# A change to a kernel

A Trainium2 kernel in Tile for eight cores. Each change is traced through the code before it is run; then its result is given, and at the end why.

## The inputs

From the reference program:

~~~python
D_MODEL = 1024
BATCH = 1
SEQ = 256
DEPTH = 2
N_MIXERS = 2
N_HEADS = 16
HEAD_DIM = D_MODEL // N_HEADS
MOBA_BLOCK = 256
MOBA_TOPK = 3
Q_CHUNK = 64
CONV_WIDTH = 31
D_FF = 2816
N_SUB = 3
N_ATTN = (DEPTH + 1) // 2
N_CONV = DEPTH // 2
EPS = 1e-6
kernel_name = "moba_conformer_conv_hybrid_adaln"
_drawn_inputs = setup_float32
def setup_float32(seed: int = 0) -> dict:
    key = jax.random.key(0)
    ks = jax.random.split(key, 24)
    D = D_MODEL
    nrm = lambda k, shape, fan_in: jax.random.normal(k, shape, jnp.float32) * (fan_in ** -0.5)
    small = lambda k, shape, s: jax.random.normal(k, shape, jnp.float32) * s
    return {
        "x": jax.random.normal(ks[0], (BATCH, SEQ, D), jnp.float32),
        "c": jax.random.normal(ks[1], (BATCH, D), jnp.float32),
        "norm_g": 1.0 + small(ks[2], (DEPTH, N_SUB, D), 0.02),
        "ada_w": nrm(ks[3], (DEPTH, D, N_SUB * 3 * D), D),
        "ada_b": small(ks[4], (DEPTH, N_SUB * 3 * D), 0.02),
        "ffn_w_in": nrm(ks[5], (DEPTH, 2, D, 2 * D_FF), D),
        "ffn_w_out": nrm(ks[6], (DEPTH, 2, D_FF, D), D_FF),
        "attn_w_qkv": nrm(ks[7], (N_ATTN, D, 3 * N_HEADS * HEAD_DIM), D),
        "attn_g_q": 1.0 + small(ks[8], (N_ATTN, HEAD_DIM), 0.02),
        "attn_g_k": 1.0 + small(ks[9], (N_ATTN, HEAD_DIM), 0.02),
        "attn_w_o": nrm(ks[10], (N_ATTN, N_HEADS * HEAD_DIM, D), N_HEADS * HEAD_DIM),
        "conv_w_pw1": nrm(ks[11], (N_CONV, D, 2 * D), D),
        "conv_b_pw1": small(ks[12], (N_CONV, 2 * D), 0.02),
        "conv_w_dw": nrm(ks[13], (N_CONV, CONV_WIDTH, D), CONV_WIDTH),
        "conv_b_dw": small(ks[14], (N_CONV, D), 0.02),
        "conv_ln_g": 1.0 + small(ks[15], (N_CONV, D), 0.02),
        "conv_ln_b": small(ks[16], (N_CONV, D), 0.02),
        "conv_w_pw2": nrm(ks[17], (N_CONV, D, D), D),
        "conv_b_pw2": small(ks[18], (N_CONV, D), 0.02),
    }
def setup_float32(seed=0):
    import zlib
    import numpy as np
    out = dict(_drawn_inputs(seed))
    spreads = {}
    factors = {'norm_g': 3.196,
     'attn_g_q': 8.0,
     'attn_g_k': 8.0,
     'conv_b_pw1': 8.0,
     'conv_b_dw': 6.927,
     'conv_ln_g': 8.0,
     'conv_ln_b': 8.0,
     'conv_b_pw2': 5.934}
    for name, (base, spread) in spreads.items():
        noise = np.random.default_rng([zlib.crc32(name.encode()), seed]).standard_normal(out[name].shape)
        drawn = base * np.exp(spread * noise) if base else spread * noise
        out[name] = __import__('jax').numpy.asarray(drawn.astype(out[name].dtype))
    for name, factor in factors.items():
        out[name] = (out[name] * factor).astype(out[name].dtype)
    return out
def setup_inputs():
    return {k: jnp.asarray(v).astype(jnp.bfloat16) for k, v in setup_float32(0).items()}
~~~

## The kernel

This version passes the check below. Lines that stand in the diff are not repeated here, as marked.

~~~python
import numpy as np
import concourse.bass as bass
from concourse import mybir
BF = mybir.dt.bfloat16
HF = mybir.dt.float16
F32 = mybir.dt.float32
I32 = mybir.dt.int32
ALU = mybir.AluOpType
ACT = mybir.ActivationFunctionType
AX = mybir.AxisListType
# ... lines 11 to 18 stand in the diff
        "c": (None, ALL),
        "ada_w": (None, ALL, None),
        "ffn_w_out": (None, None, ALL, None),
        "attn_w_o": (None, ALL, None),
        "conv_w_pw2": (None, ALL, None),
        "conv_w_dw": (None, None, ALL),
        "conv_b_dw": (None, ALL),
    }
# ... lines 27 to 43 stand in the diff
    k = np.arange(256)[None, :]
    d = (k - 128 - q).astype(np.float32)
    d[d > 0] = -1e30
    slopes = np.array([2.0 ** (-8.0 * (h + 1) / 16) for h in range(16)], np.float32)
    sl = np.repeat(slopes.reshape(8, 1, 2), 128, axis=1).reshape(1024, 2)
    return d, np.ascontiguousarray(sl)
def kernel(tc, ins, outs):
    nc = tc.nc
    V, S, P, T = nc.vector, nc.scalar, nc.gpsimd, nc.tensor
    out = outs[0]
    dist_np, slope_np = alibi_tables()
    dist_d = nc.inline_tensor(dist_np, name="alibi_dist")
    slope_d = nc.inline_tensor(slope_np, name="alibi_slope")
    from contextlib import ExitStack
    with ExitStack() as st:
        W = st.enter_context(tc.sbuf_pool(name="wts", bufs=1))
        X = st.enter_context(tc.sbuf_pool(name="xch", bufs=1))
# ... lines 61 to 88 stand in the diff
            nc.sync.dma_start(out=x_raw[16 * h:16 * h + 16, :], in_=ins["x"][0, bass.ds(pid * 16 + 128 * h, 16), :])
        for i, nm in enumerate(("attn_g_q", "attn_g_k")):
            nc.sync.dma_start(out=st1[120 + i:121 + i, :].rearrange("o (u d) -> o u d", u=2),
                              in_=ins[nm][:, None, :].broadcast_to([1, 2, 64]))
        nc.sync.dma_start(out=st1[122:123, :], in_=ins["conv_b_dw"][:, :])
# ... lines 94 to 121 stand in the diff
        P.affine_select(out=ident[:], in_=ident[:], compare_op=ALU.not_equal, fill=1.0, base=0,
# ... lines 123 to 151 stand in the diff
        load_ada(3)
        load_wi(2)
        load_wo(2)
        load_ada(4)
        wp1 = W.tile([128, 8, 2, 128], BF, name="wp1")
# ... lines 157 to 200 stand in the diff
        identf = W.tile([128, 128], F32, name="identf")
        bg2 = W.tile([128, 1], F32, name="bg2")
        gqk = W.tile([128, 2], F32, name="gqk")
        bias = W.tile([128, 2, 256], F32, name="bias")
        diag = W.tile([128, 31, 128], HF, name="diag")
        ub = W.tile([128, 288], HF, name="ub")
        gb = W.tile([128, 8], F32, name="gb")
        def params1():
            p = ps_s()
            T.matmul(p[:, 0:125], st1[0:125, :], ident[0:125, 0:125], start=True, stop=True)
            S.copy(pst1[:, 0:125], p[:, 0:125])
            V.tensor_scalar(pst1[:, 72:120], pst1[:, 72:120], RS_C, None, ALU.mult)
        def params2():
            p = ps_s()
            T.matmul(p[:, 0:127], st2[0:127, :], ident[0:127, 0:127], start=True, stop=True)
            S.copy(pst2[:, 0:127], p[:, 0:127])
            V.tensor_scalar(pst2[:, 72:80], pst2[:, 72:80], RS_C, None, ALU.mult)
            V.tensor_scalar(pst2[:, 96:127], pst2[:, 96:127], 0.5, None, ALU.mult)
        def attn_prep():
            for hh in range(2):
                V.tensor_scalar(bias[:, hh, :], dist[:], slope[:, hh:hh + 1], -1.0, ALU.mult, ALU.mult)
            V.tensor_scalar(gqk[:, 0:1], pst1[:, 120:121], -0.125 * RS_C, None, ALU.mult)
            V.tensor_scalar(gqk[:, 1:2], pst1[:, 121:122], RS_C, None, ALU.mult)
        dn = [0]
        def mk_diag(n):
# ... lines 226 to 239 stand in the diff
                gt = W.tile([128, 8], F32, name=f"gt{j}")
                V.tensor_scalar(gt[:], m[:, 16:24], 0.5, None, ALU.mult)
                gate[j] = gt[:]
            if j == 4:
                V.tensor_tensor(gb[:], m[:, 16:24], pst2[:, 88:96], ALU.mult)
        def bc(a):
# ... lines 246 to 259 stand in the diff
            V.tensor_scalar(y[:].bitcast(I32), v.bitcast(I32), -0.5, RS_MAGIC, ALU.mult, ALU.add)
            V.tensor_tensor(a[:], y[:], y[:], ALU.mult)
            V.tensor_tensor(a[:], a[:], v, ALU.mult)
# ... lines 263 to 277 stand in the diff
            return xg
# ... lines 279 to 340 stand in the diff
        def attn(j, h):
            p = ps_up()
            sq = K.tile([128, 256], HF, name="qsq")
            for m in (1, 0):
# ... lines 345 to 351 stand in the diff
            vT = K.tile([128, 128], HF, name="vT")
            S.copy(vT[:], pvt[:, 0:128])
            pm = ps_s()
            T.matmul(pm[:], oner[:], epsr[:], start=True, stop=False)
            T.matmul(pm[:], hblk[:], sq[:], start=False, stop=True)
            pv = ps_s()
            T.matmul(pv[:, 0:128], vT[:], ident[:], start=True, stop=True)
            S.copy(vS[h][:], pv[:, 0:128])
            r = rsqrt(pm[:], [128, 256], "r4")
# ... lines 361 to 367 stand in the diff
            pe = K.tile([128, 2, 128 * nk], HF, name=f"pe{h}", bufs=1)
            sm = K.tile([128, 2], F32, name="sm")
            rs = K.tile([128, 2], F32, name="rs2")
            dg = K.tile([128, 2, 128], HF, name="dg")
            pcs = [ps_up(), ps_up()]
            for hh in range(2):
                for kb in range(nk):
                    T.matmul(pcs[hh][:, 128 * kb:128 * kb + 128], qT[64 * hh:64 * hh + 64, :], kT[kb][64 * hh:64 * hh + 64, :],
                             start=True, stop=True)
                V.tensor_tensor_reduce(sc[:, hh, :], pcs[hh][:, 0:128 * nk], bias[:, hh, 256 - 128 * nk:256], 1.0, 3e38,
                                       ALU.add, ALU.min, mn[:, hh:hh + 1])
                S.activation(pe[:, hh, :], sc[:, hh, :], ACT.Exp, scale=-1.0, bias=mn[:, hh:hh + 1], accum_out=sm[:, hh:hh + 1])
# ... lines 380 to 386 stand in the diff
                for kb in range(nk):
# ... lines 388 to 394 stand in the diff
                    T.matmul(po[64 * hh:64 * hh + 64, 0:128], vS[kb][:, 64 * hh:64 * hh + 64], pts[:, hh * nk + kb, :],
# ... lines 396 to 402 stand in the diff
            th = K.tile([128, 128], F32, name="cth")
            for m in (1, 0):
                for kt in range(8):
# ... lines 406 to 423 stand in the diff
            ps = ps_s()
            for r in range(8):
                T.matmul(ps[:, 0:16], ones[:], u[:, r, :], start=(r == 0), stop=(r == 7))
            mean = K.tile([128, 16], F32, name="mean")
            V.tensor_scalar(mean[:], ps[:, 0:16], 1.0 / 1024, None, ALU.mult)
            z = K.tile([128, 8, 16], F32, name="z")
            V.tensor_tensor(z[:], u[:], mean[:, None, :].broadcast_to([128, 8, 16]), ALU.subtract)
            m2 = K.tile([128, 16], F32, name="m2")
            V.tensor_tensor(m2[:], mean[:], mean[:], ALU.mult)
            pq = ps_s()
            for r in range(8):
                T.matmul(pq[:, 0:16], ones[:], sq[:, r, :], start=(r == 0), stop=(r == 7))
            var = K.tile([128, 16], F32, name="var")
            V.scalar_tensor_tensor(var[:], pq[:, 0:16], EPS, m2[:], ALU.add, ALU.subtract)
            V.tensor_tensor(z[:], z[:], bc(pst2[:, 72:80]), ALU.mult)
            r = rsqrt(var[:], [128, 16], "rs")
            V.tensor_tensor(z[:], z[:], r[:, None, :].broadcast_to([128, 8, 16]), ALU.mult)
            V.tensor_tensor(z[:], z[:], bc(pst2[:, 80:88]), ALU.add)
            tz = K.tile([128, 8, 16], F32, name="zth")
            S.activation(tz[:], z[:], ACT.Tanh, scale=0.5)
# ... lines 444 to 473 stand in the diff
                    yield from attn(j, h)
                elif j == 4:
                    yield from conv(j, h)
                else:
                    yield from ffn(j, (0, 0, 1, 2, 2, 3)[j], h)
                if j < 5:
                    yield from resid(j, h)
            yield from emit_out(h)
# ... lines 482 to 509 stand in the diff
~~~

## The check

Each version is built for the chip and then run in the instruction-level simulator with its race detector on. The run must end, and the outputs must be finite and agree with the reference within bounds. A version can fail by a data race, a semaphore race, a deadlock, NaN or inf, wrong values, a read of memory that it has not written, or a refusal by the build. The simulator fills memory that was never written with NaN and refuses most reads of bytes that still belong to an earlier tile. Tile gives a tile its slot at its first write; tiles of one tag take their slots in the order in which the code first writes them, while other ready work may be reordered; a deadlock over slots is found when the kernel is built.

## Change 1, to the kernel above

~~~diff
--- before.py
+++ after.py
@@ -11,8 +11,10 @@
 G = [list(range(8))]
 ALL = ("core_a", "core_b", "hbm")
 EPS = 1e-6
+EPS_HI, EPS_LO = 9.9837779998779296875e-07, 1e-6 - 9.9837779998779296875e-07
 RS_MAGIC, RS_M, RS_N, RS_C = float(0x5F3759DF), -3.334442, 4.997493, 0.37550926
 DEPTH = 3
+SLICE = 1.8
 MOD_GAP = (0, 8.0, 8.0, 8.0, 8.0, 8.0)
 def input_shard_spec():
     return {
@@ -27,17 +29,18 @@
 def merge(chains):
     ready = [t for t, _ in chains]
     gens = [g for _, g in chains]
+    urgent = [True] * len(gens)
     live = set(range(len(gens)))
-    free = 0.0
+    free, cur = 0.0, 0
     while live:
-        i = min(live, key=lambda k: (ready[k], k))
-        t = max(ready[i], free)
+        t = max(free, min(ready[k] for k in live))
+        i = min((k for k in live if ready[k] <= t), key=lambda k: (not urgent[k], k != cur, k))
         try:
-            pe, lat = gens[i].send(None)
+            pe, lat, urgent[i] = gens[i].send(None)
         except StopIteration:
             live.discard(i)
             continue
-        free = t + pe
+        free, cur = t + pe, i
         ready[i] = free + lat
 def alibi_tables():
     q = np.arange(128)[:, None]
@@ -61,28 +64,45 @@
         K = st.enter_context(tc.sbuf_pool(name="wrk", bufs=2))
         PS = st.enter_context(tc.psum_pool(name="ps", bufs=1))
         def ps_up():
-            return PS.tile([128, 512], F32, tag="up", bufs=4, name="ps_up")
+            return PS.tile([128, 512], F32, tag="up", bufs=3, name="ps_up")
         def ps_y():
-            return PS.tile([128, 512], F32, tag="y", bufs=2, name="ps_y")
+            return PS.tile([128, 256], F32, tag="y", bufs=3, name="ps_y")
         def ps_s():
             return PS.tile([128, 256], F32, tag="s", bufs=2, name="ps_s")
         c_raw = W.tile([128, 1], BF, name="c_raw")
         nc.scalar.dma_start(out=c_raw[:], in_=ins["c"][0, :].rearrange("(p o) -> p o", o=1))
         st1 = W.tile([128, 128], BF, name="st1")
         st2 = W.tile([128, 128], BF, name="st2")
-        nc.sync.dma_start(out=st1[0:72, :], in_=ins["ada_b"][0, :].rearrange("(r p) -> r p", p=128))
-        nc.sync.dma_start(out=st1[72:120, :], in_=ins["norm_g"].rearrange("l s (r p) -> (l s r) p", p=128))
         ada = []
+        bulk_q = []
+        chain = []
+        def bulk(out_, in_, us):
+            bulk_q.append((out_, in_, us))
+        def dep(d, on, why):
+            tc.add_manual_dep(d.ins, on.ins.name, mybir.DependencyInfo(
+                mybir.DependencyClass.Sync, mybir.DependencyReason.DATA), reason=why)
+        def bulk_go(us, after=None):
+            while bulk_q and us > 0:
+                out_, in_, t = bulk_q.pop(0)
+                us -= t
+                d = nc.sync.dma_start(out=out_, in_=in_)
+                if after is not None:
+                    dep(d, after, "behind the send")
+                elif len(chain) >= DEPTH:
+                    dep(d, chain[-DEPTH], "pace")
+                chain.append(d)
         def load_ada(j):
-            t = W.tile([128, 3072], BF, tag="ada", bufs=3, name="ada")
+            t = W.tile([128, 3072], BF, tag="ada", bufs=6, name="ada")
             src = ins["ada_w"][j // 3, :, (j % 3) * 3072:(j % 3) * 3072 + 3072]
             for v in range(3):
                 if j == 0:
-                    nc.scalar.dma_start(out=t[:, 1024 * v:1024 * v + 1024], in_=src[:, 1024 * v:1024 * v + 1024])
+                    nc.sync.dma_start(out=t[:, 1024 * v:1024 * v + 1024], in_=src[:, 1024 * v:1024 * v + 1024])
                 else:
-                    bulk(t[:, 1024 * v:1024 * v + 1024], src[:, 1024 * v:1024 * v + 1024])
+                    bulk(t[:, 1024 * v:1024 * v + 1024], src[:, 1024 * v:1024 * v + 1024], 0.77)
             ada.append(t)
         load_ada(0)
+        nc.scalar.dma_start(out=st1[0:72, :], in_=ins["ada_b"][0, :].rearrange("(r p) -> r p", p=128))
+        nc.scalar.dma_start(out=st1[72:120, :], in_=ins["norm_g"].rearrange("l s (r p) -> (l s r) p", p=128))
         pid = nc.sync.partition_id()
         x_raw = W.tile([32, 1024], BF, name="x_raw")
         for h in range(2):
@@ -94,28 +114,21 @@
         nc.sync.dma_start(out=st1[123:125, :],
                           in_=ins["conv_b_pw1"].rearrange("o (m f) -> (o m) f", m=2)[:, bass.ds(pid * 128, 128)])
         wi, wo = [], []
-        chain = []
-        def bulk(out_, in_):
-            d = nc.sync.dma_start(out=out_, in_=in_)
-            if len(chain) >= DEPTH:
-                tc.add_manual_dep(d.ins, chain[-DEPTH].ins.name,
-                                  mybir.DependencyInfo(mybir.DependencyClass.Sync, mybir.DependencyReason.DATA), reason="pace")
-            chain.append(d)
         def load_wi(n):
             l, w = n // 2, n % 2
-            t = W.tile([128, 8, 2, 352], BF, tag="wi", bufs=3, name=f"wi{n}")
+            t = W.tile([128, 8, 2, 352], BF, tag="wi", bufs=4, name=f"wi{n}")
             for kt in range(8):
                 src = ins["ffn_w_in"][l, w, kt * 128:(kt + 1) * 128, :].rearrange("p (two f) -> p two f", two=2)
-                bulk(t[:, kt], src[:, :, bass.ds(pid * 352, 352)])
+                bulk(t[:, kt], src[:, :, bass.ds(pid * 352, 352)], 0.52)
             wi.append(t)
         def load_wo(n):
             l, w = n // 2, n % 2
             t = W.tile([128, 3, 1024], BF, tag="wo", bufs=4, name=f"wo{n}")
             V.memset(t[0:32, 2, :], 0.0)
             src = ins["ffn_w_out"][l, w]
-            bulk(t[:, 0, :], src[0:128, :])
-            bulk(t[:, 1, :], src[128:256, :])
-            bulk(t[32:128, 2, :], src[256:352, :])
+            bulk(t[:, 0, :], src[0:128, :], 0.77)
+            bulk(t[:, 1, :], src[128:256, :], 0.77)
+            bulk(t[32:128, 2, :], src[256:352, :], 0.6)
             wo.append(t)
         ident = W.tile([128, 128], HF, name="ident")
         V.memset(ident[:], 0.0)
@@ -123,29 +136,33 @@
                         pattern=[[-1, 128]], channel_multiplier=1)
         ones = W.tile([128, 128], HF, name="ones")
         V.memset(ones[:], 1.0)
-        epsr = W.tile([1, 256], F32, name="epsr")
-        V.memset(epsr[:], EPS)
-        oner = W.tile([1, 128], F32, name="oner")
+        epsr = W.tile([2, 256], BF, name="epsr")
+        V.memset(epsr[:], EPS_LO)
+        V.memset(epsr[0:1, :], EPS_HI)
+        oner = W.tile([2, 128], BF, name="oner")
         V.memset(oner[:], 1.0)
-        load_wi(0)
-        load_ada(1)
-        load_wo(0)
-        nc.sync.dma_start(out=st2[0:72, :], in_=ins["ada_b"][1, :].rearrange("(r p) -> r p", p=128))
-        nc.sync.dma_start(out=st2[72:80, :], in_=ins["conv_ln_g"].rearrange("o (r p) -> (o r) p", p=128))
-        nc.sync.dma_start(out=st2[80:88, :], in_=ins["conv_ln_b"].rearrange("o (r p) -> (o r) p", p=128))
-        nc.sync.dma_start(out=st2[88:96, :], in_=ins["conv_b_pw2"].rearrange("o (r p) -> (o r) p", p=128))
-        nc.sync.dma_start(out=st2[96:127, :], in_=ins["conv_w_dw"][0])
+        warm = W.tile([128, 1], F32, name="warm")
+        S.activation(warm[:], ones[:, 0:1], ACT.Tanh)
         slope = W.tile([128, 2], F32, name="slope")
         nc.sync.dma_start(out=slope[:], in_=slope_d[bass.ds(pid * 128, 128), :])
+        load_wi(0)
+        load_wo(0)
+        load_ada(1)
+        dist = W.tile([128, 256], F32, name="dist")
+        bulk(dist[:], dist_d[:], 0.36)
+        bulk(st2[0:72, :], ins["ada_b"][1, :].rearrange("(r p) -> r p", p=128), 0.1)
+        bulk(st2[72:80, :], ins["conv_ln_g"].rearrange("o (r p) -> (o r) p", p=128), 0.05)
+        bulk(st2[80:88, :], ins["conv_ln_b"].rearrange("o (r p) -> (o r) p", p=128), 0.05)
+        bulk(st2[88:96, :], ins["conv_b_pw2"].rearrange("o (r p) -> (o r) p", p=128), 0.05)
+        bulk(st2[96:127, :], ins["conv_w_dw"][0], 0.1)
+        bulk_go(9.0)
         wqkv = W.tile([128, 8, 3, 128], BF, name="wqkv")
-        for k4 in range(4):
-            for m in range(3):
+        for m in (1, 0, 2):
+            for k4 in range(4):
                 src = ins["attn_w_qkv"][0, k4 * 256:(k4 + 1) * 256, :].rearrange("(kt p) f -> p kt f", p=128)
-                bulk(wqkv[:, 2 * k4:2 * k4 + 2, m, :], src[:, :, bass.ds(pid * 128 + m * 1024, 128)])
-        dist = W.tile([128, 256], F32, name="dist")
-        bulk(dist[:], dist_d[:])
+                bulk(wqkv[:, 2 * k4:2 * k4 + 2, m, :], src[:, :, bass.ds(pid * 128 + m * 1024, 128)], 0.36)
         wao = W.tile([128, 1024], BF, name="wao")
-        bulk(wao[:], ins["attn_w_o"][0])
+        bulk(wao[:], ins["attn_w_o"][0], 0.77)
         load_ada(2)
         load_wi(1)
         load_wo(1)
@@ -157,44 +174,46 @@
         for k2 in range(2):
             for m in range(2):
                 src = ins["conv_w_pw1"][0, k2 * 512:(k2 + 1) * 512, :].rearrange("(kt p) f -> p kt f", p=128)
-                bulk(wp1[:, 4 * k2:4 * k2 + 4, m, :], src[:, :, bass.ds(pid * 128 + m * 1024, 128)])
+                bulk(wp1[:, 4 * k2:4 * k2 + 4, m, :], src[:, :, bass.ds(pid * 128 + m * 1024, 128)], 0.72)
         wp2 = W.tile([128, 1024], BF, name="wp2")
-        bulk(wp2[:], ins["conv_w_pw2"][0])
+        bulk(wp2[:], ins["conv_w_pw2"][0], 0.77)
         load_ada(5)
         load_wi(3)
         load_wo(3)
-        rx_m = [X.tile([128, 8, 24], F32, name=f"rx_m{j}") for j in range(6)]
+        rx_m = [X.tile([128, 8, 24 if j else 16], F32, name=f"rx_m{j}") for j in range(6)]
         rx_h = [[X.tile([128, 8, 128], HF, name=f"rx_h{j}{h}") for h in range(2)] for j in range(6)]
         rx_y = [[X.tile([128, 8, 128], HF, name=f"rx_y{j}{h}") for h in range(2)] for j in range(6)]
         rx_c = [X.tile([128, 8, 16], HF, name=f"rx_c{h}") for h in range(2)]
         rx_z = [X.tile([128, 8, 16], HF, name=f"rx_z{h}") for h in range(2)]
         rx_o = [X.tile([128, 1024], BF, name=f"rx_o{h}") for h in range(2)]
-        shared = rx_m + sum(rx_h, []) + sum(rx_y, []) + rx_c + rx_z + rx_o
+        rx_g = X.tile([128, 8, 8], F32, name="rx_g")
+        shared = [rx_g] + rx_m + sum(rx_h, []) + sum(rx_y, []) + rx_c + rx_z + rx_o
         cc = st.enter_context(tc.collective(replica_groups=G, shared_outs=[t[:] for t in shared], sems=len(shared)))
         sem_of = {id(t): s for t, s in zip(shared, cc.sems)}
         EN = mybir.EngineType
         st.enter_context(tc.manual_schedule(engines={EN.PE, EN.Activation, EN.DVE, EN.Pool}))
-        def send(dst, src, **kw):
+        def send(dst, src, after=None, **kw):
             s = sem_of[id(dst)]
             inc = cc.remote_dma_broadcast_einops(dst[:], src, remote_sem=s, **kw)
             cc.wait_inc(s, inc, acquire=[dst[:]])
+            if after is not None:
+                bulk_go(SLICE, after)
         c_t = W.tile([128, 1], F32, name="c_t")
         S.activation(c_t[:], c_raw[:], ACT.Tanh, scale=0.5)
-        c_s = W.tile([128, 1], F32, name="c_s")
-        V.tensor_scalar(c_s[:], c_t[:], 0.5, 0.5, ALU.mult, ALU.add)
         c_f = W.tile([128, 1], F32, name="c_f")
-        V.tensor_tensor(c_f[:], c_s[:], c_raw[:], ALU.mult)
+        V.scalar_tensor_tensor(c_f[:], c_t[:], 1.0, c_raw[:], ALU.add, ALU.mult)
         c2 = W.tile([128, 2], HF, name="c2")
         V.tensor_copy(c2[:, 0:1], c_f[:])
         V.tensor_tensor(c2[:, 1:2], c_f[:], c2[:, 0:1], ALU.subtract)
         gp, shift, gate = [None] * 6, [None] * 6, [None] * 6
-        def mods_send(j):
+        def mods_send(j, lo=0, hi=24, dst=None):
             pm = ps_s()
-            for i in range(24):
-                T.matmul(pm[:, 2 * i:2 * i + 2], ada[j][:, 128 * i:128 * i + 128], c2[:], start=True, stop=True)
-            ms = K.tile([128, 24], F32, name="msend")
-            V.tensor_reduce(ms[:], pm[:, 0:48].rearrange("p (c two) -> p c two", two=2), AX.X, ALU.add)
-            send(rx_m[j], ms[:], repeat="R p f -> S p R f")
+            n = hi - lo
+            for i in range(n):
+                T.matmul(pm[:, 2 * i:2 * i + 2], ada[j][:, 128 * (lo + i):128 * (lo + i) + 128], c2[:], start=True, stop=True)
+            ms = K.tile([128, n], F32, name=f"msend{n}")
+            V.tensor_reduce(ms[:], pm[:, 0:2 * n].rearrange("p (c two) -> p c two", two=2), AX.X, ALU.add)
+            send(rx_m[j] if dst is None else dst, ms[:], repeat="R p f -> S p R f")
         pst1 = W.tile([128, 128], F32, name="pst1")
         pst2 = W.tile([128, 128], F32, name="pst2")
         hblk = W.tile([128, 128], HF, name="hblk")
@@ -226,14 +245,19 @@
             for t in range(dn[0], min(31, dn[0] + n)):
                 P.tensor_scalar(diag[:, t, :], ident[:], pst2[:, 96 + t:97 + t], None, ALU.mult)
             dn[0] += n
-        def mods_fin(j):
-            b = (pst1 if j < 3 else pst2)[:, 24 * (j % 3):24 * (j % 3) + 24]
-            m = W.tile([128, 24], F32, name=f"mod{j}")
-            V.tensor_reduce(m[:], rx_m[j][:].rearrange("p r c -> p c r"), AX.X, ALU.add)
-            V.tensor_tensor(m[:], m[:], b, ALU.add)
+        mod = [W.tile([128, 24], F32, name=f"mod{j}") for j in range(6)]
+        def mods_sum(j, rx, lo, hi):
+            b = (pst1 if j < 3 else pst2)[:, 24 * (j % 3) + lo:24 * (j % 3) + hi]
+            m = mod[j]
+            V.tensor_reduce(m[:, lo:hi], rx[:].rearrange("p r c -> p c r"), AX.X, ALU.add)
+            V.scalar_tensor_tensor(m[:, lo:hi], m[:, lo:hi], 0.5, b, ALU.mult, ALU.add)
+        def mods_pre(j):
+            m = mod[j]
             g = W.tile([128, 8], F32, name=f"gp{j}")
             V.scalar_tensor_tensor(g[:], m[:, 8:16], 1.0, pst1[:, 72 + 8 * j:80 + 8 * j], ALU.add, ALU.mult)
             gp[j], shift[j] = g, m[:, 0:8]
+        def mods_gate(j):
+            m = mod[j]
             if j == 1:
                 gate[j] = m[:, 16:24]
             else:
@@ -246,14 +270,13 @@
             return a[:, :, None].broadcast_to([128, 8, 16])
         def v3(t):
             return t.rearrange("p (k a) -> p k a", k=8)
-        xT = [W.tile([128, 128], F32, name=f"xT{h}") for h in range(2)]
+        xTT = W.tile([128, 256], F32, name="xT")
+        xT = [xTT[:, 128 * h:128 * h + 128] for h in range(2)]
         def load_xT():
             p = ps_s()
             for kt in range(8):
                 T.matmul(p[:, 32 * kt:32 * kt + 32], x_raw[:, 128 * kt:128 * kt + 128], ident[0:32, 0:32], start=True, stop=True)
-            pv = p[:].rearrange("p (k a) -> p k a", k=8)
-            for h in range(2):
-                V.tensor_copy(v3(xT[h][:]), pv[:, :, 16 * h:16 * h + 16])
+            V.tensor_copy(xTT[:].rearrange("p (h k a) -> p h k a", h=2, k=8), p[:].rearrange("p (k h a) -> p h k a", k=8, h=2))
         def rsqrt(v, shape, name):
             y = K.tile(shape, F32, name=name + "_y")
             a = K.tile(shape, F32, name=name + "_a")
@@ -263,15 +286,17 @@
             V.scalar_tensor_tensor(a[:], a[:], RS_M, a[:], ALU.add, ALU.mult)
             V.scalar_tensor_tensor(y[:], a[:], RS_N, y[:], ALU.add, ALU.mult)
             return y
-        stat = {}
-        def norm_a(j, h, x):
-            sq = K.tile([128, 128], HF, name="sq")
+        def norm_sq(x, n=128):
+            sq = K.tile([128, n], HF, name=f"sq{n}")
             S.activation(sq[:], x, ACT.Square, scale=1.0 / 32)
+            return sq
+        def norm_a(sq):
+            n = sq.shape[1] // 8
             p = ps_s()
-            T.matmul(p[:, 0:16], oner[:], epsr[:, 0:16], start=True, stop=False)
+            T.matmul(p[:, 0:n], oner[:], epsr[:, 0:n], start=True, stop=False)
             for kt in range(8):
-                T.matmul(p[:, 0:16], ones[:], sq[:, 16 * kt:16 * kt + 16], start=False, stop=(kt == 7))
-            stat[h] = p
+                T.matmul(p[:, 0:n], ones[:], sq[:].rearrange("p (h k a) -> p k h a", k=8, a=16)[:, kt], start=False, stop=(kt == 7))
+            return p[:, 0:n]
         def norm_b(j, h, x):
             xg = K.tile([128, 128], F32, name="xg")
             V.tensor_tensor(v3(xg[:]), v3(x), bc(gp[j]), ALU.mult)
@@ -279,62 +304,60 @@
         def norm_c(j, h, xg, r):
             V.tensor_tensor(v3(xg[:]), v3(xg[:]), r[:, None, :].broadcast_to([128, 8, 16]), ALU.mult)
             hs = K.tile([128, 128], HF, name="hs", bufs=3)
-            V.tensor_tensor(v3(hs[:]), v3(xg[:]), bc(shift[j]), ALU.add)
-            send(rx_h[j][h], hs[:], repeat="R p f -> S p R f")
+            last = V.tensor_tensor(v3(hs[:]), v3(xg[:]), bc(shift[j]), ALU.add)
+            send(rx_h[j][h], hs[:], after=last, repeat="R p f -> S p R f")
         def resid(j, h):
             p = ps_s()
-            T.matmul(p[:, 0:128], identf[:], xT[h][:], start=True, stop=False)
+            T.matmul(p[:, 0:128], identf[:], xT[h], start=True, stop=False)
             for r in range(8):
                 T.matmul(p[:, 0:128], ident[:], rx_y[j][h][:, r, :], start=False, stop=(r == 7))
             x = p[:, 0:128]
+            sq = norm_sq(x)
             xg = norm_b(j + 1, h, x)
-            norm_a(j + 1, h, x)
-            S.copy(xT[h][:], x)
-            yield 1.0, 0.2
-            r = rsqrt(stat[h][:, 0:16], [128, 16], "rs")
+            S.copy(xT[h], x)
+            yield 0.8, 0.45, True
+            r = rsqrt(norm_a(sq), [128, 16], "rs")
             norm_c(j + 1, h, xg, r)
-            yield 0.0, 3.6
+            yield 0.25, 3.9, False
         def hk(j, h, kt):
             return rx_h[j][h][:].rearrange("p r (k a) -> p k r a", k=8)[:, kt]
         def proj_send(j, h, g, lhs, rhs, nk):
             ys = K.tile([128, 8, 128], HF, name="ys", tag="ys", bufs=3)
             yv = ys[:].rearrange("p s (k a) -> p k s a", k=8)
             for q in range(4):
-                if q % 2 == 0:
-                    py = ps_y()
-                c0 = 256 * (q % 2)
+                py = ps_y()
                 for o in range(2):
                     for i in range(nk):
-                        T.matmul(py[:, c0 + 128 * o:c0 + 128 * o + 128], lhs(i, 2 * q + o), rhs(i), start=(i == 0), stop=(i == nk - 1))
-                src = py[:, c0:c0 + 256].rearrange("p (k s a) -> p k s a", k=2, s=8)
-                na = (0, 2, 0, 1)[q]
-                for o in range(na):
-                    S.activation(yv[:, 2 * q + o], src[:, o], ACT.Identity, scale=g[:, 2 * q + o:2 * q + o + 1])
-                if na < 2:
-                    V.tensor_tensor(yv[:, 2 * q + na:2 * q + 2], src[:, na:2],
-                                    g[:, 2 * q + na:2 * q + 2, None, None].broadcast_to([128, 2 - na, 8, 16]), ALU.mult)
+                        T.matmul(py[:, 128 * o:128 * o + 128], lhs(i, 2 * q + o), rhs(i), start=(i == 0), stop=(i == nk - 1))
+                src = py[:].rearrange("p (k s a) -> p k s a", k=2, s=8)
+                if q % 2 == 0:
+                    for o in range(2):
+                        S.activation(yv[:, 2 * q + o], src[:, o], ACT.Identity, scale=g[:, 2 * q + o:2 * q + o + 1])
+                else:
+                    last = V.tensor_tensor(yv[:, 2 * q:2 * q + 2], src,
+                                           g[:, 2 * q:2 * q + 2, None, None].broadcast_to([128, 2, 8, 16]), ALU.mult)
                 if q == 3:
-                    send(rx_y[j][h], ys[:], rearrange="R p S f -> S p R f")
-                yield 0.135 * nk, (2.3 if q == 3 else 0.0)
+                    send(rx_y[j][h], ys[:], after=last, rearrange="R p S f -> S p R f")
+                yield 0.135 * nk, (2.4 if q == 3 else 0.0), q == 3
         OFF = (0, 128, 224)
         def ffn(j, n, h):
-            pa, pb = ps_up(), ps_up()
             g = K.tile([128, 3, 128], HF, name="g")
-            for two, pp in ((0, pa), (1, pb)):
+            for two in range(2):
+                pp = ps_up()
                 for i in range(3):
                     for kt in range(8):
                         T.matmul(pp[:, 128 * i:128 * i + 128], wi[n][:, kt, two, OFF[i]:OFF[i] + 128], hk(j, h, kt),
                                  start=(kt == 0), stop=(kt == 7))
                     if i < 2:
-                        yield 0.54, 0.0
+                        yield 0.54, 0.0, False
                 if two == 0:
                     th = K.tile([128, 384], F32, name="th")
-                    S.activation(th[:], pa[:, 0:384], ACT.Tanh, scale=0.5)
+                    S.activation(th[:], pp[:, 0:384], ACT.Tanh, scale=0.5)
                     sg = K.tile([128, 384], F32, name="sg")
-                    V.scalar_tensor_tensor(sg[:], th[:], 1.0, pa[:, 0:384], ALU.add, ALU.mult)
-                    yield 0.54, 0.0
-            V.scalar_tensor_tensor(g[:].rearrange("p i t -> p (i t)"), sg[:], 0.5, pb[:, 0:384], ALU.mult, ALU.mult)
-            yield 0.54, 0.8
+                    V.scalar_tensor_tensor(sg[:], th[:], 1.0, pp[:, 0:384], ALU.add, ALU.mult)
+                    yield 0.54, 0.0, False
+            V.scalar_tensor_tensor(g[:].rearrange("p i t -> p (i t)"), sg[:], 0.5, pp[:, 0:384], ALU.mult, ALU.mult)
+            yield 0.54, 0.8, False
             yield from proj_send(j, h, gate[j], lambda i, o: wo[n][:, i, 128 * o:128 * o + 128], lambda i: g[:, i, :], 3)
         kT = [W.tile([128, 128], HF, name=f"kT{h}") for h in range(2)]
         vS = [W.tile([128, 128], HF, name=f"vS{h}") for h in range(2)]
@@ -345,7 +368,7 @@
                 for kt in range(8):
                     T.matmul(p[:, 128 * m:128 * m + 128], wqkv[:, kt, m, :], hk(j, h, kt), start=(kt == 0), stop=(kt == 7))
                 S.activation(sq[:, 128 * m:128 * m + 128], p[:, 128 * m:128 * m + 128], ACT.Square, scale=0.125)
-                yield 0.54, 0.0
+                yield 0.54, 0.0, False
             pvt = ps_s()
             for kt in range(8):
                 T.matmul(pvt[:, 0:128], wqkv[:, kt, 2, :], hk(j, h, kt), start=(kt == 0), stop=(kt == 7))
@@ -361,7 +384,7 @@
             qT = K.tile([128, 128], HF, name="qT")
             V.scalar_tensor_tensor(kT[h][:], p[:, 128:256], gqk[:, 1:2], r[:, 128:256], ALU.mult, ALU.mult)
             V.scalar_tensor_tensor(qT[:], p[:, 0:128], gqk[:, 0:1], r[:, 0:128], ALU.mult, ALU.mult)
-            yield 1.3, 3.0
+            yield 0.8, 3.2, True
             nk = h + 1
             sc = K.tile([128, 2, 128 * nk], F32, name=f"sc{h}", bufs=1)
             mn = K.tile([128, 2], F32, name="mn")
@@ -380,7 +403,7 @@
             for hh in range(2):
                 V.reciprocal(rs[:, hh:hh + 1], sm[:, hh:hh + 1])
                 V.tensor_scalar(dg[:, hh, :], ident[:], rs[:, hh:hh + 1], None, ALU.mult)
-            yield 0.14 * nk, 2.0
+            yield 0.14 * nk, 2.0, True
             pt = ps_up()
             pts = K.tile([128, 2 * nk, 128], HF, name=f"pts{h}", bufs=1)
             for hh in range(2):
@@ -388,7 +411,7 @@
                     i = hh * nk + kb
                     T.matmul(pt[:, 128 * i:128 * i + 128], pe[:, hh, 128 * kb:128 * kb + 128], dg[:, hh, :], start=True, stop=True)
             S.copy(pts[:].rearrange("p i t -> p (i t)"), pt[:, 0:256 * nk])
-            yield 0.14 * nk, 0.8
+            yield 0.14 * nk, 0.8, True
             po = ps_s()
             for hh in range(2):
                 for kb in range(nk):
@@ -396,7 +419,7 @@
                              start=(kb == 0), stop=(kb == nk - 1))
             o = K.tile([128, 128], HF, name="o")
             V.tensor_copy(o[:], po[:, 0:128])
-            yield 0.14 * nk, 0.5
+            yield 0.14 * nk, 0.5, True
             yield from proj_send(j, h, gate[j], lambda i, oo: wao[:, 128 * oo:128 * oo + 128], lambda i: o[:], 1)
         def conv(j, h):
             p = ps_up()
@@ -406,18 +429,18 @@
                     T.matmul(p[:, 128 * m:128 * m + 128], wp1[:, kt, m, :], hk(j, h, kt), start=(kt == 0), stop=(kt == 7))
                 if m == 1:
                     S.activation(th[:], p[:, 128:256], ACT.Tanh, scale=0.5, bias=bg2[:])
-                    yield 0.54, 0.0
+                    yield 0.54, 0.0, False
             aa = K.tile([128, 128], F32, name="caa")
             V.tensor_scalar(aa[:], p[:, 0:128], pst1[:, 123:124], None, ALU.add)
             V.scalar_tensor_tensor(ub[:, 30 + 128 * h:158 + 128 * h], th[:], 1.0, aa[:], ALU.add, ALU.mult)
-            yield 0.54, 0.9
+            yield 0.54, 0.9, False
             pc = ps_up()
             for t in range(31):
                 T.matmul(pc[:, 0:128], diag[:, t, :], ub[:, 128 * h + t:128 * h + t + 128], start=(t == 0), stop=(t == 30))
             cs = K.tile([128, 128], HF, name="cs")
             S.activation(cs[:], pc[:, 0:128], ACT.Identity, bias=pst1[:, 122:123])
             send(rx_c[h], cs[:].rearrange("p (s a) -> p s a", s=8), rearrange="R p S f -> S p R f")
-            yield 2.1, 1.8
+            yield 2.1, 1.8, True
             u = rx_c[h]
             sq = K.tile([128, 8, 16], HF, name="usq")
             S.activation(sq[:], u[:], ACT.Square, scale=1.0 / 32)
@@ -444,30 +467,29 @@
             zs = K.tile([128, 8, 16], HF, name="zs")
             V.scalar_tensor_tensor(zs[:], tz[:], 1.0, z[:], ALU.add, ALU.mult)
             send(rx_z[h], zs[:], rearrange="R p S f -> S p R f")
-            V.tensor_tensor(v3(xT[h][:]), v3(xT[h][:]), bc(gb), ALU.add)
-            yield 0.6, 5.5
+            V.tensor_tensor(v3(xT[h]), v3(xT[h]), bc(gb), ALU.add)
+            yield 0.6, 5.5, False
             zr = rx_z[h][:].rearrange("p r a -> p (r a)")
             yield from proj_send(j, h, gate[j], lambda i, oo: wp2[:, 128 * oo:128 * oo + 128], lambda i: zr, 1)
         def emit_out(h):
             p = ps_s()
-            T.matmul(p[:, 0:128], identf[:], xT[h][:], start=True, stop=False)
+            T.matmul(p[:, 0:128], identf[:], xT[h], start=True, stop=False)
             for r in range(8):
                 T.matmul(p[:, 0:128], ident[:], rx_y[5][h][:, r, :], start=False, stop=(r == 7))
             xb = K.tile([128, 128], BF, name="xb")
             V.tensor_copy(xb[:], p[:, 0:128])
-            yield 0.8, 0.4
+            yield 0.8, 0.4, True
             ob = K.tile([16, 1024], BF, name="ob", tag="ys", bufs=3)
             for q in range(4):
-                if q % 2 == 0:
-                    po = ps_y()
-                c0 = 256 * (q % 2)
+                po = ps_y()
+                c0 = 0
                 for k in range(2):
                     kt = q * 2 + k
                     T.matmul(po[0:16, c0 + 128 * k:c0 + 128 * k + 128], xb[:, 16 * kt:16 * kt + 16], ident[:], start=True, stop=True)
                 (V.tensor_copy if q % 2 else S.copy)(ob[:, 256 * q:256 * q + 256], po[0:16, c0:c0 + 256])
             send(rx_o[h], ob[:], repeat="R p f -> S (R p) f")
             nc.sync.dma_start(out=out[0, 128 * h:128 * h + 128, :], in_=rx_o[h][:])
-            yield 0.6, 0.0
+            yield 0.6, 0.0, False
         def half(h):
             for j in range(6):
                 if j == 1:
@@ -482,28 +504,35 @@
         def mods():
             for j in range(1, 6):
                 mods_send(j)
-                yield 0.6, 4.0
+                yield 0.6, 4.0, True
                 if j == 1:
                     params2()
                     attn_prep()
                     V.tensor_scalar(bg2[:], pst1[:, 124:125], 0.5, None, ALU.mult)
-                mods_fin(j)
+                mods_sum(j, rx_m[j], 0, 24)
+                mods_pre(j)
+                mods_gate(j)
                 mk_diag(8)
-                yield 0.0, MOD_GAP[j]
-        mods_send(0)
+                yield 0.0, MOD_GAP[j], True
+        mods_send(0, 0, 16)
+        mods_send(0, 16, 24, rx_g)
         load_xT()
+        params1()
+        sq0 = norm_sq(xTT[:], 256)
+        r0 = rsqrt(norm_a(sq0), [128, 32], "rs0")
+        mods_sum(0, rx_m[0], 0, 16)
+        mods_pre(0)
+        for h in range(2):
+            xg = norm_b(0, h, xT[h])
+            norm_c(0, h, xg, r0[:, 16 * h:16 * h + 16])
+        mods_sum(0, rx_g, 16, 24)
+        mods_gate(0)
         V.tensor_copy(identf[:], ident[:])
         V.memset(hblk[:], 0.0)
         V.memset(hblk[0:64, 0:64], 1.0)
         V.memset(hblk[64:128, 64:128], 1.0)
         V.memset(ub[:, 0:30], 0.0)
-        params1()
-        rs0 = []
-        for h in range(2):
-            norm_a(0, h, xT[h][:])
-            rs0.append(rsqrt(stat[h][:, 0:16], [128, 16], "rs"))
-        mods_fin(0)
-        for h in range(2):
-            xg = norm_b(0, h, xT[h][:])
-            norm_c(0, h, xg, rs0[h])
-        merge([(0.0, half(0)), (0.8, half(1)), (4.0, mods())])
+        pw = ps_up()
+        for i in range(30):
+            T.matmul(pw[:, 0:128], ident[:], ident[:], start=True, stop=True)
+        merge([(0.0, half(0)), (0.8, half(1)), (5.0, mods())])
~~~

### Trace

1. The hunks, in order.
- Constants: `EPS_HI`, `EPS_LO` and `SLICE = 1.8` are added.
- `merge`: a segment now yields three values; urgent chains go first, then the current chain, then the lowest index.
- PSUM: `up` goes to 3 bufs, `y` to 3 bufs of [128, 256], and `s` stays at 2.
- `bulk` only appends to `bulk_q`; `bulk_go` issues the DMAs. Tag `ada` gets 6 bufs and `wi` gets 4.
- `epsr` and `oner` become two-row BF tiles, and `warm` is added. The load order changes, with one `bulk_go(9.0)`.
- `rx_m[0]` shrinks to 16 columns and `rx_g` is added. `send(after=...)` calls `bulk_go(SLICE, after)`.
- `c_f` loses a factor of 0.5. `mods_send` takes a range, and `mods_fin` is split in three.
- `xT` becomes two slices of one tile. `norm_sq` and `norm_a` are reworked.
- `proj_send`, `ffn`, `attn`, `conv` and `emit_out` get new yields and tiles.
- The prologue and the starting time of `mods()` change.

2. PSUM space. Tags `up`, `y` and `s` take 3 + 3 + 2 = 8 banks, because a [128, 256] F32 tile is padded to one bank. That is exactly the 8 banks.

3. Scale of the modulation. `c_f` is now (tanh + 1)·c, twice the SiLU. `mods_sum` computes `m*0.5 + b`, so the factor returns before the bias. For j = 0, columns 0:16 come from `rx_m[0]` and 16:24 from `rx_g`, each reduced over its 8 ranks. The values agree.

4. Epsilon. `epsr` row 0 holds `EPS_HI` and row 1 holds `EPS_LO`; the two rows of ones in `oner` add them. The matmul has K = 2, both operands in BF, into fp32 PSUM. The sum is 1e-6 up to bf16 rounding of the small part.

5. `norm_a` with 256 columns: `sq` is laid out (h k a). The view "p k h a" at kt gives [2, 16], which fills `p[:, 0:32]`. `r0` has 32 columns, taken 16 per half. This matches `xTT`, which is written as (h k a).

6. Does each bulk load still come before its reader in the code? Tile takes dependencies from the order of the traced accesses, so a load that is issued after its reader gives that reader nothing to wait for. The queue has to be run by hand.
- `bulk_go(9.0)`: wi0 4.16, wo0 2.14, ada1 2.31 and dist 0.36 leave 0.03; `st2[0:72]` is then issued.
- Left in order: four `st2` pieces (0.25), 12 wqkv pieces of 0.36, wao, ada2, wi1, wo1, ada3, wi2, wo2, ada4, wp1 (4 × 0.72), wp2, ada5, wi3, wo3.

7. Slices. `bulk_go(SLICE, after)` runs only from `norm_c` and from q == 3 of `proj_send`. The `mods_send` calls and the conv sends have no `after`. Numbering the calls:
- S1: four `st2` pieces and 5 wqkv. S2: 5 or 6 wqkv, by float rounding. S3: the rest of wqkv, wao, ada2 part 0 under either rounding.
- S4: ada2 parts 1, 2 and wi1 #1. S5: four of wi1. S6: three of wi1, wo1 part 0.
- S7: wo1 parts 1, 2, ada3 part 0. S8: ada3 parts 1, 2, wi2 #1. S9: four of wi2. S10: three of wi2, wo2 part 0.
- S11: wo2 parts 1, 2, ada4 part 0. S12: ada4 parts 1, 2 (0.26 left), wp1 #1. S13: three of wp1 (1.08, 0.36, −0.36).
- S14: wp2 (1.03 left), ada5 part 0 (0.26 left), ada5 part 1 (−0.51, stop). S15: ada5 part 2 first.

8. `merge`, first trips. half 0 runs at 0 and 0.54. At 1.08 half 1 is urgent by its initial value, takes over, and stays current until 4.32, when it becomes ready at 5.12. half 0 runs to 5.40, `mods_send(1)` runs at 5.40, and half 0 finishes its ffn segments at 7.08. half 1 projects 7.08–8.70 (S3), then half 0 8.70–10.32 (S4). The mods finish for j = 1 runs at 10.32, so mods is ready at 18.32. The residuals give S5 at 12.35 (half 1) and S6 at 13.97 (half 0).

9. Half 1 now leads. Does `attn` for h = 1 read `kT[0]` before it is written? half 1 starts at 16.5; its third segment runs at 17.58 and it is ready again at 21.58. `mods_send(2)` runs at 18.38. half 0 starts at 18.98, and its third segment, which writes `kT[0]` and `vS[0]`, runs at 20.06. The loop over `kT[kb]` in half 1 comes at 21.58, so the write is first. ada2 was complete at S4.

10. Middle trips. The mods finish for j = 2 runs at 22.98, ready 30.98. half 1 projects at 25.72 (S7), half 0 at 27.86 (S8). S9 falls at 29.91. `mods_send(3)` runs at 31.6, with ada3 complete since S8. S10 falls at 32.2. The finish for j = 3 runs at 36.22, ready 44.22. For ffn j = 2, wi1 and wo1 were complete by S7. Projections: half 1 40.54–42.16 (S11), half 0 42.16–43.78 (S12). `mods_send(4)` runs at 44.22, after S12 completed ada4, by a narrow margin.

11. Last `mods_send`. After 44.82 half 1's residual gives S13 at 46.07, and half 0's gives S14 at 47.57. The finish for j = 4 runs at 44.82 + 4.0 = 48.82, so mods is ready at 56.82. half 1 runs ffn j = 3 from 50.22 to 53.46, half 0 from 53.46 to 56.70 (ready 57.5). At 56.70 mods is not ready, so half 1 runs q = 0 of its projection to 57.105. At 57.105 mods is ready and urgent, while half 1 is `False`, so `mods_send(5)` is traced there.

12. The next slice, S15, belongs to q == 3 of that same projection, two segments further on. At `mods_send(5)` only columns 0:2048 of `ada[5]` have a traced DMA. The matmuls with i = 16..23 read `ada[j][:, 128 * i:128 * i + 128]`, columns 2048 to 3071, whose DMA sits at the head of `bulk_q`. The tag has 6 bufs for 6 tiles, so no earlier load filled these bytes. The later DMA can only be ordered after the read.

13. Could a small error in the times save it? mods would have to come about 0.8 µs later, beyond the start of q = 3 at about 57.9. The sums are fixed constants evaluated at build time, and the one rounding doubt (S2) vanishes at S3. The order is therefore the same on every run.

14. Remaining places. wi3, wo3 and wp2 are read later or already issued; wp1 is complete at S13. No more than three `up` tiles are live at once in the traced segments. These places raise nothing met sooner.

15. Forecast: the gate columns of the last modulation read weight bytes that no DMA has written. The simulator holds NaN there, so the unwritten read is met first and NaN would be its consequence. It is certain on every schedule, and no other fault was found.

Verdict before the run: it reads memory that it has not written, or goes out of bounds (chance of passing: 8 in 100).

### Result

The version was refused by the build.

~~~text
ValueError: Not enough space for pool "wrk" with 37.9375 kb per partition, max_allocated=0 in MemoryType.SB. There was 12.34375 kb per partition left
Pool allocated at kernel.py:75
~~~

## Trying a fix

Pool "wrk" needs 37.9375 kb per partition and 12.34375 kb is left, so 25.59375 kb is missing. The change raised tag "ada" from 3 to 6 bufs (3 × 6 kb = 18 kb) and "wi" from 3 to 4 (11 kb). A repair has to free the difference. Either line alone is too little, and four ada slots with three wi slots free only 23 kb, so both go back. The lazy queue needs no extra slots: each reused slot's last reader is traced long before the new first write. Step 12 holds a second fault: mods_send(5) precedes the last ada5 DMA. Queueing load_ada(5) before wp2 puts all three parts in S14 (1.8, 1.03, 0.26 left), and wp2 moves to S15, before its conv readers.

~~~diff
--- before.py
+++ after.py
@@ -93,5 +93,5 @@
                 chain.append(d)
         def load_ada(j):
-            t = W.tile([128, 3072], BF, tag="ada", bufs=6, name="ada")
+            t = W.tile([128, 3072], BF, tag="ada", bufs=3, name="ada")
             src = ins["ada_w"][j // 3, :, (j % 3) * 3072:(j % 3) * 3072 + 3072]
             for v in range(3):
@@ -117,5 +117,5 @@
         def load_wi(n):
             l, w = n // 2, n % 2
-            t = W.tile([128, 8, 2, 352], BF, tag="wi", bufs=4, name=f"wi{n}")
+            t = W.tile([128, 8, 2, 352], BF, tag="wi", bufs=3, name=f"wi{n}")
             for kt in range(8):
                 src = ins["ffn_w_in"][l, w, kt * 128:(kt + 1) * 128, :].rearrange("p (two f) -> p two f", two=2)
@@ -176,7 +176,7 @@
                 src = ins["conv_w_pw1"][0, k2 * 512:(k2 + 1) * 512, :].rearrange("(kt p) f -> p kt f", p=128)
                 bulk(wp1[:, 4 * k2:4 * k2 + 4, m, :], src[:, :, bass.ds(pid * 128 + m * 1024, 128)], 0.72)
+        load_ada(5)
         wp2 = W.tile([128, 1024], BF, name="wp2")
         bulk(wp2[:], ins["conv_w_pw2"][0], 0.77)
-        load_ada(5)
         load_wi(3)
         load_wo(3)
~~~

The patch frees 29 kb, so 41.34375 kb stands against 37.9375 kb. Reused slots add waits, but ada3, ada4, ada5 and wi3 are first written after mods_send(0), mods_send(1), mods_send(2) and the first ffn are traced, so no cycle over slots arises. All of ada5 is issued at 47.57, before its read at 57.105; wi3 and wo3 still finish by S18. The remaining risk is a fault in the left-out lines or a race that the build refusal hid. Chance of passing: 77 in 100.

The patched version passed the check.

The run confirms the space repair; the patched version was not run on a chip. It cures the refusal and keeps the queue and its slices, giving up the extra `ada` and `wi` slots, so a reused slot again waits for its old readers. No run tested moving `load_ada(5)` alone. That order still rests on the times in the yields: `mods_send(j)` has no guard that its loads were issued.

## Why change 1 failed

The rule that decides the case is that all SBUF pools open together share one budget of bytes per partition, of which the SBUF page of the Trainium skill calls about 208 KiB usable on trn2. The pool that the refusal names is only the one that no longer fits. Before the change, the tags `ada` and `wi` of pool `wts` stood at 3 bufs each, and the three pools fitted together.

For the second fault, which no run showed, the rule is the trace order: a load that is traced after its reader gives that reader nothing to wait for.

On a chip. The build refuses this version, so no program exists and nothing reaches a chip.

On a chip. The build refuses this version, so no program exists and nothing reaches a chip.

The trace in hindsight. Step 2 adds up PSUM only, and no step adds up SBUF. Step 1 records "Tag `ada` gets 6 bufs and `wi` gets 4", and step 12 uses "The tag has 6 bufs for 6 tiles" without asking whether six fit. Step 15 is false where it says that the unwritten read is met first: the build refuses the version before anything runs.

The refusal could be foreseen. The tiles of `wts` and `xch` come to roughly 195.5 KiB of about 208, while printed `wrk` tiles such as `ys`, `th`, `sg`, `r4_y`, `r4_a`, `sc0`, `sc1`, the `pe` and `pts` tiles, `xg` and `z` already come to 24 KiB, about twice what is left.

The second fault, `mods_send(5)` before the third part of `ada[5]`, holds on a recount, but no run showed it. Step 12 is false where it gives S15 to half 1's interrupted projection. After `mods_send(5)` neither half is urgent or current, so `merge` takes half 0, ready at 57.5, and S15 falls in its q == 3 at about 58.9. That is still after the read. The patched version issues all of ada5 in S14.

To carry over. When a change raises `bufs` on large SBUF tags, multiply the added slots by their bytes per partition and add up the pools against the usable partition before tracing any ordering. The pool named in the refusal need not be the one that grew.
